# A change to a kernel

A Trainium2 kernel in raw Bass. Each change is traced through the code before it is run; then its result is given, and at the end why.

## The inputs

From the reference program:

~~~python
D_MODEL = 1024
BATCH = 1
SEQ = 256
DEPTH = 1
DEC_BATCH = 8
DEC_SEQ = 1
PAST_LEN = 2048
PAGE_SIZE = 128
HG_HEADS = 8
HG_KEY = 128
HG_VAL = D_MODEL // HG_HEADS
HG_KW = HG_HEADS * HG_KEY
HG_VW = HG_HEADS * HG_VAL
HG_CHUNK = 32
POOL_WINDOWS = (2, 4, 8, 16)
POOL_GROUPS = 4
POOL_W = D_MODEL
POOL_GW = POOL_W // POOL_GROUPS
POOL_BUF = 15
N_EXPERTS = 32
TOP_K = 4
D_FF = D_MODEL
SWIGLU_LIMIT = 7.0
SWIGLU_ALPHA = 1.702
MOE_BLOCK = 128
PLE_DIM = 256
EPS = 1e-6
IN_COLS = 2 * HG_KW + 2 * HG_VW + POOL_W + 2 * D_MODEL
kernel_name = "hgrn2_pool_gated_moe_ple_step"
_drawn_inputs = setup_inputs
def setup_inputs(seed: int = 0) -> dict:
    key = jax.random.key(seed)
    ks = iter(jax.random.split(key, 32))
    def nrm(shape, scale):
        return scale * jax.random.normal(next(ks), shape, jnp.float32)
    def gain(shape):
        return 1.0 + nrm(shape, 0.05)
    return {
        "x_prompt": nrm((BATCH, SEQ, D_MODEL), 1.0),
        "x_sample": nrm((DEC_BATCH, DEC_SEQ, D_MODEL), 1.0),
        "p_prompt": nrm((DEPTH, BATCH, SEQ, PLE_DIM), 1.0),
        "p_sample": nrm((DEPTH, DEC_BATCH, DEC_SEQ, PLE_DIM), 1.0),
        "state_hgrn": nrm((DEPTH, DEC_BATCH, HG_HEADS, HG_KEY, HG_VAL), 0.5),
        "state_pool": nrm((DEPTH, DEC_BATCH, POOL_BUF, POOL_W), 1.0),
        "g_mix": gain((DEPTH, D_MODEL)),
        "w_in": nrm((DEPTH, D_MODEL, IN_COLS), D_MODEL ** -0.5),
        "hg_lb_logits": nrm((DEPTH + 1, HG_KW), 0.1),
        "hg_norm": gain((DEPTH, HG_VAL)),
        "w_pool": nrm((DEPTH, POOL_GROUPS, POOL_GW, POOL_GW), POOL_GW ** -0.5),
        "pool_scale": gain((DEPTH, POOL_W)),
        "w_out": nrm((DEPTH, D_MODEL, D_MODEL), D_MODEL ** -0.5),
        "g_ffn": gain((DEPTH, D_MODEL)),
        "w_router": nrm((DEPTH, D_MODEL, N_EXPERTS), D_MODEL ** -0.5),
        "b_router": nrm((DEPTH, N_EXPERTS), 0.01),
        "w_gate": nrm((DEPTH, N_EXPERTS, D_MODEL, D_FF), D_MODEL ** -0.5),
        "b_gate": nrm((DEPTH, N_EXPERTS, D_FF), 0.01),
        "w_up": nrm((DEPTH, N_EXPERTS, D_MODEL, D_FF), D_MODEL ** -0.5),
        "b_up": nrm((DEPTH, N_EXPERTS, D_FF), 0.01),
        "w_down": nrm((DEPTH, N_EXPERTS, D_FF, D_MODEL), D_FF ** -0.5),
        "b_down": nrm((DEPTH, N_EXPERTS, D_MODEL), 0.01),
        "g_ple": gain((DEPTH, D_MODEL)),
        "w_ple_gate": nrm((DEPTH, D_MODEL, D_MODEL), D_MODEL ** -0.5),
        "w_ple_proj": nrm((DEPTH, PLE_DIM, D_MODEL), PLE_DIM ** -0.5),
        "g_final": gain((D_MODEL,)),
    }
def setup_inputs(seed=0):
    import zlib
    import numpy as np
    out = dict(_drawn_inputs(seed))
    spreads = {}
    factors = {'b_gate': 8.0, 'b_up': 8.0, 'b_down': 8.0, 'g_ple': 7.31}
    for name, (base, spread) in spreads.items():
        noise = np.random.default_rng([zlib.crc32(name.encode()), seed]).standard_normal(out[name].shape)
        drawn = base * np.exp(spread * noise) if base else spread * noise
        out[name] = __import__('jax').numpy.asarray(drawn.astype(out[name].dtype))
    for name, factor in factors.items():
        out[name] = (out[name] * factor).astype(out[name].dtype)
    return out
~~~

## The kernel

This version passes the check below. Parts that the changes do not touch are left out, as marked.

~~~python
from contextlib import ExitStack
import numpy as np
import concourse.bass as bass
from concourse import mybir
F32 = mybir.dt.float32
I32 = mybir.dt.int32
U32 = mybir.dt.uint32
ALU = mybir.AluOpType
ACT = mybir.ActivationFunctionType
AX_X = mybir.AxisListType.X
P = 128
D = 1024
SEQ = 256
NS = 8
# ... lines 15 to 47 left out
def bank_jobs():
# ... lines 49 to 83 left out
    jobs += [(("rank",), 4, "v"), (("wT",), 5, "a")]
# ... lines 85 to 93 left out
def build(nc, x_prompt, x_sample, p_prompt, p_sample, state_hgrn, state_pool, g_mix, w_in,
# ... lines 95 to 100 left out
    drain_count, before = {}, {}
    seen, last = {"a": 0, "v": 0}, {}
    for name, bank, e in jobs:
        seen[e] += 1
        drain_count[name] = seen[e]
        before[name] = last.get(bank)
        last[bank] = name
    with ExitStack() as ctx:
        def sem(name):
            return ctx.enter_context(nc.semaphore(name))
        arena = ctx.enter_context(nc.sbuf_tensor("arena", [P, 53208], F32))
        bank = [ctx.enter_context(nc.psum_tensor(f"bank{n}", [P, HALF], F32)) for n in range(8)]
# ... lines 113 to 132 left out
        before_t = view(take(P), P)
        ones = view(take(P), P)
# ... lines 135 to 239 left out
        s_dve = sem("vector_step")
        s_act = sem("scalar_step")
        s_const = sem("constants_ready")
        s_x = [sem(f"x_tile{t}_loaded") for t in range(NT)]
        s_w0 = [sem(f"quarter{n}_of_first_chunk_loaded") for n in range(4)]
        s_w = [sem(f"w_in_slot{n}_loaded") for n in range(NSLOT)]
        names = ("gmix pscale gffnr lbin hgn br wr wpool s0 wout bufrows bias bdown wproj gple gfin ptok").split()
        ld = {n: sem(f"{n}_loaded") for n in names}
        s_rows = sem("normalised_rows_ready")
        s_sumsq = sem("squares_summed")
        s_sqs = sem("squares_of_sample_rows_summed")
        s_osq = sem("sample_output_rms_ready")
        s_lb = sem("lower_bound_ready")
        s_lbe = sem("lower_bound_exponentials")
        s_sig = sem("sigmoid_in_sbuf")
        s_tfull = sem("tmp_filled")
        s_fdone = sem("forget_gate_ready")
        s_prep = sem("hgrn_vector_step")
        s_prepa = sem("hgrn_scalar_step")
        s_sczero = sem("score_buffer_zeroed")
        s_gsg = sem("output_gate_sigmoid")
        s_gaf = sem("merge_gate_applied")
        s_flat = sem("sample_output_normalised")
        s_qm = sem("sample_queries_ready")
        s_vrows = sem("sample_values_in_dram")
        s_spread = [sem(f"sample_values_spread_{n}") for n in range(3)]
        s_snew = sem("new_sample_state")
        s_decay = sem("sample_state_decayed")
        s_snst = sem("sample_state_stored")
        s_merged = sem("merged_slice_ready")
        s_rt = sem("router_vector_step")
        s_rta = sem("router_exponentials")
        s_oh = sem("token_selectors_ready")
        s_ohw = sem("weighted_selectors_ready")
        s_used = sem("granule_used")
        s_gr = [sem(f"granule{g}_loaded") for g in range(RING)]
        s_twin = [sem(f"two_places{g}_loaded") for g in range(RING // 2)]
        s_half = [sem(f"first_half_of_last_piece{n}_loaded") for n in range(2)]
        s_ple = [sem(f"embedding_gate_weights{g}_loaded") for g in range(4)]
        s_yh = sem("first_half_of_last_output_in_psum")
        s_yhs = sem("first_half_of_last_output_in_sbuf")
        s_xTk = sem("turned_slice_times_gain_ready")
        s_xTg = sem("turned_x_without_last_pair_times_gain")
        s_ust = sem("pooling_rows_stored")
        s_pooled = sem("pooled_rows_ready")
        s_gate = sem("gate_sums_ready")
        s_up = sem("up_sums_ready")
        s_uph = sem("first_half_of_last_up_sums_ready")
        s_gclip = sem("gate_clipped")
        s_gsig = sem("gate_sigmoid_ready")
        s_uclip = sem("up_clipped")
        s_actr = sem("activation_ready")
        s_xg = sem("gathered_rows_in_psum")
        s_xe = sem("expert_input_ready")
        s_cT = sem("combine_matrix_in_psum")
        s_c = sem("combine_matrix_ready")
        s_aT = sem("activation_transposed")
        s_aTs = sem("activation_transposed_in_sbuf")
        s_y = sem("expert_output_in_psum")
        s_ys = sem("expert_output_in_sbuf")
        s_mix = sem("combined_slice_in_psum")
        s_mixed = sem("combined_slice_added_to_turned_x")
        s_esel = sem("expert_selector_ready")
        s_xs = sem("sample_rows_in_four_row_groups")
# ... lines 304 to 309 stand in the diff
        s_end = sem("experts_done")
        s_stst = sem("prompt_state_stored")
        s_dloop = sem("vector_step_in_expert")
        s_sq3 = sem("squares_before_gate_summed")
        s_r3 = sem("rms_before_gate_ready")
        s_xfin = sem("x_final")
        s_sqf = sem("final_squares_summed")
        s_fin = sem("final_rms_ready")
        s_xog = sem("final_rows_times_gain")
        s_yout = sem("y_ready")
        s_yout_a = sem("first_half_of_last_tile_ready")
        s_kept = sem("old_pool_rows_stored")
        s_out = sem("outputs_stored")
        n_out = [0]
        def fill_done(ins, name):
            ins.then_inc(filled, 1)
        def wait_filled(eng, name):
            eng.wait_ge(filled, order[name] + 1)
        def wait_drained(eng, name):
            eng.wait_ge(drained[drainer[name]], drain_count[name])
        def drain_done(ins, name):
            ins.then_inc(drained[drainer[name]], 1)
        def job_bank(name):
            return bank[jobs[order[name]][1]]
        def lanes(t):
            return slice(0, TS[t])
        def toks(t):
            return slice(t * P, t * P + TS[t])
        def every_fourth(a):
            return a.rearrange("r (g p j) -> r g p j", g=2, j=4)
        def by_fours(a):
            return a.rearrange("r (g j p) -> r g p j", g=2, j=4)
        def half_by_fours(a):
            return a.rearrange("r (j p) -> r p j", j=4)
        def half_every_fourth(a):
            return a.rearrange("r (p j) -> r p j", j=4)
        def halves(h):
            return slice(h * HALF, (h + 1) * HALF)
        def pieces(t):
            return range(2 if t < 2 else 4)
        def cols(t, n):
            return halves(n) if t < 2 else slice(n * 256, (n + 1) * 256)
        def piece(name):
            _, t, n = name
            return job_bank(name)[:, :] if t < 2 else job_bank(name)[32 * n:32 * n + NS, 0:256]
        def gate_cols(t, n):
            return slice(256 + 256 * n, 512 + 256 * n) if t == 1 and n > 0 else cols(t, n)
        def gate_piece(r, t, n):
            return job_bank(("pg" + r, t, n))[:, 0:256] if t == 1 and n > 0 else piece(("pg" + r, t, n))
        last_use = [("q", 3), ("q", 7), ("f", 3), ("f", 7), ("v", "s", 3), ("v", 1, 1),
                    ("gT", 3), ("gT", 7), ("gaT", 3), ("gaT", 7)]
        rows_of = state_pool.rearrange("o b j d -> (o b j) d")
        o_jobs = [("o", t, half) for t in range(2) for half in range(2)]
        def turned_bank(name, dst, copy):
            _, t, half = name
            n = TS[t]
            ks_ = slice(4 * half, 4 * half + 4) if t < 2 else slice(0, KD)
            src = job_bank(name)[:, 0:(ks_.stop - ks_.start) * n].rearrange("p (k t) -> p k t", t=n)
            copy(name, dst[:, ks_, toks(t)], src)
        OPENING, STEADY = (2, 3, 6, 7), (0, 1, 6, 7)
        def nth(at_):
            return at_ - sum(n < at_ for n in early)
        def place_of(at_):
            return (nth(at_) + len(early)) % RING
# ... lines 374 to 377 left out
        def _(sp):
# ... lines 379 to 381 left out
            for c, (_, col) in enumerate(W_CHUNKS):
                if c >= NSLOT:
                    wait_filled(sp, last_use[c - NSLOT])
                for n in range(4 if c == 0 else 0):
                    ks_ = slice(2 * n, 2 * n + 2)
# ... lines 387 to 403 left out
            def load_twins(i, e, count):
                for at_ in range(count):
# ... lines 406 to 481 left out
        def _(pool):
# ... lines 483 to 490 left out
            step(pool.memset(ones, 1.0))
            step(pool.memset(eps, EPS))
            pool.memset(stat, 0.0).then_inc(s_const, 1)
            step(pool.memset(before_t, 1.0))
            step(pool.affine_select(out=before_t, in_=before_t, compare_op=ALU.is_gt, fill=0.0, base=0,
# ... lines 496 to 553 left out
            for r in range(4):
                rows = slice(r * NE, (r + 1) * NE)
# ... lines 556 to 560 left out
            for r in range(4):
                rows = slice(r * NE, (r + 1) * NE)
                step(pool.tensor_copy(esel[rows].rearrange("p (e c) -> p e c", e=2),
                                      ident[rows, r * NE:r * NE + 2].unsqueeze(2).to_broadcast([NE, 2, CAP])))
            for r in range(4):
                rows = slice(r * NE, (r + 1) * NE)
# ... lines 567 to 593 left out
        def _(pe):
# ... lines 595 to 597 left out
            def turn_half_rows(tag, src, t, half, n_used=0):
# ... lines 599 to 607 left out
                fill_done(ins, name)
# ... lines 609 to 626 left out
            def chunk_step(kind, n, k, signal=None):
                w = w_slot[chunk_no[(kind, n)] % NSLOT]
                for t in range(2):
# ... lines 630 to 634 left out
                    if k == KD - 1:
                        fill_done(ins, name)
# ... lines 637 to 642 left out
            def turned_blocks(tag, kind, blocks):
                for c in blocks:
# ... lines 645 to 650 left out
                    fill_done(ins, name)
            def sample_rows(kind, chunks):
# ... lines 653 to 658 left out
                for k in range(KD):
                    for j in range(4):
# ... lines 661 to 663 left out
                        if k == KD - 1:
                            fill_done(ins, (kind, "s", j))
# ... lines 666 to 672 left out
            fill_done(pe.transpose(bank[7][:, 0:33], lgin[0:33, :], ident[0:33, 0:33]), ("lb",))
# ... lines 674 to 681 left out
            for k in range(KD):
                pe.wait_ge(s_w0[k // 2], 16)
                for h in range(4):
                    ins = pe.matmul(job_bank(("q", h))[:, 0:T], w_slot[0][:, k, h * P:(h + 1) * P], hT[:, k, :],
                                    start=(k == 0), stop=(k == KD - 1))
                    if k == KD - 1:
                        fill_done(ins, ("q", h))
            for kind in ("q", "f"):
                for h in range(4 if kind == "q" else 0, H):
# ... lines 691 to 697 left out
                    fill_done(ins, (kind, h))
# ... lines 699 to 710 left out
            for h in range(H):
                ins = pe.matmul(bank[7][0:NS, 2 * P + h:2 * P + h + 1], qk_s[:, h, :], ones[:, 0:1],
                                start=True, stop=True)
            fill_done(ins, ("os",))
# ... lines 715 to 717 left out
            for t in range(2):
                for half in range(2):
# ... lines 720 to 725 left out
                    fill_done(ins, name)
            for t in range(2):
                for half in range(2):
# ... lines 729 to 732 left out
                    fill_done(ins, name)
# ... lines 734 to 737 left out
            def state_steps(t, half):
                for c in range(4):
                    begin(("dS", t, half, c))
                for j in range(4):
                    hh = slice((4 * half + j) * P, (4 * half + j + 1) * P)
                    for c in range(4):
                        rr = slice(CH * c, CH * c + CH)
                        ins = pe.matmul(job_bank(("dS", t, half, c))[:, j * P:(j + 1) * P], ktok[rr, t, hh],
                                        v[rr, t, hh], start=True, stop=True)
                        if j == 3:
                            fill_done(ins, ("dS", t, half, c))
# ... lines 749 to 753 left out
            for t in range(2):
                for half in range(2):
# ... lines 756 to 772 left out
                    fill_done(ins, name)
# ... lines 774 to 776 left out
            for half in range(2):
# ... lines 778 to 782 left out
                fill_done(ins, name)
# ... lines 784 to 793 left out
            fill_done(ins, ("bo",))
# ... lines 795 to 801 left out
            for c in range(KD):
# ... lines 803 to 809 left out
                fill_done(ins, name)
# ... lines 811 to 815 left out
            def product(tag, t, src, w, slices=KD):
                if t < 2:
                    for half in range(2):
# ... lines 819 to 822 left out
                                            start=(k == 0), stop=(k == slices - 1))
                            if t == 0 and half == 0 and k == 0:
                                ins.then_inc(s_used, 4)
                        fill_done(ins, name)
                else:
                    begin((tag, 2, 0))
                    for k in range(slices):
                        pe.wait_ge(s_merged, k + 1)
                        for n in pieces(t):
                            ins = pe.matmul(piece((tag, 2, n)), src[:, k, toks(2)],
                                            quarter(w, k, n), start=(k == 0), stop=(k == slices - 1))
                            if k == slices - 1:
                                fill_done(ins, (tag, 2, n))
            product("x1", 2, mT, wout)
            product("x1", 0, mT, wout)
            def merge_product(half, ks):
                name = ("x1", 1, half)
                for k in ks:
                    if k == 0:
                        begin(name)
                    ins = pe.matmul(job_bank(name)[:, :], mT[:, k, toks(1)], wout[:, k, halves(half)],
                                    start=(k == 0), stop=(k == KD - 1))
                    if k == KD - 1:
                        fill_done(ins, name)
            def turn_x(t, half, n_used=0):
                for n in pieces(t)[2 * half:2 * half + 2] if t == 2 else (half,):
                    wait_drained(pe, ("x1", t, n))
                name, n = ("xq", t, half), TS[t]
                begin(name)
                for j, k in enumerate(range(4 * half, 4 * half + 4) if t < 2 else range(KD)):
                    if t == 2 and k == 4:
                        wait_drained(pe, ("x1", 2, 3))
                    ins = pe.transpose(job_bank(name)[:, j * n:(j + 1) * n], x[0:n, t, k * P:(k + 1) * P],
                                       ident[0:n, 0:n])
                    if j == 0 and n_used:
                        ins.then_inc(s_used, n_used)
                fill_done(ins, name)
            def logits(out, t, ks):
                for k in ks:
                    for c in (0, 32, 64, 96)[:1 if t < 2 else 4]:
                        ins = pe.matmul(out[c:c + TS[t], t * NE:(t + 1) * NE], hT[:, k, toks(t)], wr[:, k, :],
                                        start=(k == 0), stop=(k == KD - 1), skip_group_check=True)
                return ins
            merge_product(0, range(4))
            turn_x(2, 0)
            turn_x(0, 0)
            turn_x(0, 1)
            merge_product(0, range(4, KD))
            pe.wait_ge(ld["wr"], 16)
            begin(("lg", 0))
            wait_drained(pe, ("xq", 2, 0))
            logits(bank[0], 2, range(KD))
            wait_drained(pe, ("xq", 0, 1))
            fill_done(logits(bank[0], 0, range(KD)), ("lg", 0))
            merge_product(1, range(KD))
            def rank(t, lhs, rows, s, start, stop):
                return pe.matmul(bank[4][rows, t * NE:(t + 1) * NE], lhs, msk[lanes(s), s, :], start=start, stop=stop,
                                 skip_group_check=True)
            def count(s, start, stop):
                return pe.matmul(bank[4][0:8, 3 * NE:4 * NE], ones[lanes(s), 0:8], msk[lanes(s), s, :], start=start,
                                 stop=stop, skip_group_check=True)
            turn_x(1, 0, 6)
            begin(("rank",))
            pe.wait_ge(s_rt, 1)
# ... lines 887 to 917 stand in the diff
                    rows = slice(32 * r, 32 * r + NS)
                    pe.matmul(bank[OPENING[r]][:, j * P:(j + 1) * P], x[rows, 2, j * P:(j + 1) * P], oh[rows, 2, :],
                              start=False, stop=False, skip_group_check=True, tile_position=(32 * r, 0))
            def turn_weights():
                pe.wait_ge(s_rt, 4)
                begin(("wT",))
                for t in range(NT):
                    for r in range(4):
                        ins = pe.matmul(bank[5][r * NE:(r + 1) * NE, toks(t)], wdn[lanes(t), t, :],
                                        ident[lanes(t), lanes(t)], start=True, stop=True, tile_position=(0, r * NE))
                fill_done(ins, ("wT",))
            def down_bias(k):
                rows = slice(k // 4 * NE, (k // 4 + 1) * NE)
                pe.matmul(bank[4 + k % 4][:, 0:T], bias_dd[rows, k % 4:HALF:4], wT[rows, :], start=True,
                          stop=False, skip_group_check=True, tile_position=(rows.start, 0))
            def turn_x1(k):
                for t in range(NT):
                    pe.matmul(bank[4 + k % 4][:, toks(t)], x[lanes(t), t, k * P:(k + 1) * P], ident[lanes(t), lanes(t)],
                              start=(t == 0), stop=False, skip_group_check=True)
            def turn_embeddings():
                pe.wait_ge(ld["ptok"], 32)
                for k in range(2):
                    begin(("pT", k))
                    for t in range(NT):
                        ins = pe.transpose(job_bank(("pT", k))[:, toks(t)], ptok[lanes(t), t, k * P:(k + 1) * P],
                                           ident[lanes(t), lanes(t)])
                    fill_done(ins, ("pT", k))
            def hp(one):
                return slice(CAP * one, CAP * one + CAP)
            def gather(ks, banks, signal=None, n_used=1):
                for k in ks:
                    for t in range(2):
                        ins = pe.matmul(bank[banks[k // 2]][:, (k % 2) * P:(k % 2 + 1) * P], x[:, t, k * P:(k + 1) * P], oh[:, t, :],
                                        start=(k % 2 == 0 and t == 0), stop=False, skip_group_check=True)
                        if signal and k == 0 and t == 0:
                            ins.then_inc(signal, n_used)
            def gather_samples(halves_, banks):
                for j in range(2):
                    for r in [r for half in halves_ for r in (2 * half, 2 * half + 1)]:
                        rows = slice(32 * r, 32 * r + NS)
                        ins = pe.matmul(bank[banks[r]][:, j * P:(j + 1) * P], x[rows, 2, j * P:(j + 1) * P], oh[rows, 2, :],
                                        start=False, stop=True, skip_group_check=True, tile_position=(32 * r, 0))
                        if j == 1 and r % 2 == 1:
                            ins.then_inc(s_xg, 1)
            def turn_half(out, src, c):
                for j in range(4):
                    k = 4 * c + j
                    ins = pe.transpose(out[c][:, j * P:(j + 1) * P], src[:, k * P:(k + 1) * P], ident)
                return ins
            def project(t, n):
                name = ("pp", t, n)
                begin(name)
                for k in range(2):
                    for j in ((n,) if t < 2 else range(4)):
                        ins = pe.matmul(piece(("pp", t, j)), pT[k][:, toks(t)], wproj[:, k, cols(t, j)],
                                        start=(k == 0), stop=(k == 1))
                        if k == 1:
                            fill_done(ins, ("pp", t, j))
            def pair(i0, n, opening=False, late=False, biased=False, last=False, project_tiles=False, alone=False, twins=False,
                     next_twins=False):
                i = i0 + n
                n_used = 2 if twins else 1
                def granules(m, g, n=n, twins=twins):
                    for one in range(2):
# ... lines 982 to 1025 left out
                                    k = 2 * g + j
                                    for one in range(2):
                                        ins = pe.matmul(out[c][hp(one), :],
                                                        src[:, k * P + CAP * one:k * P + CAP * one + CAP],
                                                        w[one][:, j, halves(c)], start=False, stop=(k == KD - 1))
                                        if c == 1 and j == 1 and one == 0:
                                            ins.then_inc(s_used, n_used)
                                if c == 0:
                                    ins.then_inc(s_uph, 1)
                            continue
                        halved = last and (m, g) == (2, 3)
                        if halved:
                            w = [gran[(2 * NGRAN * PER - 2 + one) % RING] for one in range(2)]
                            for one in range(2):
                                pe.wait_ge(s_half[one], 16)
                        else:
                            w = list(granules(m, g))
                        for j in range(2):
                            if halved and j == 1:
                                w = list(granules(m, g))
                            k = 2 * g + j
                            for c in range(2):
                                if halved and j == 1 and c == 1:
                                    ins.then_inc(s_yh, 1)
                                for one in range(2):
                                    ins = pe.matmul(out[c][hp(one), :],
                                                    src[:, k * P + CAP * one:k * P + CAP * one + CAP],
                                                    w[one][:, j, halves(c)], start=(first and k == 0),
                                                    stop=(k == KD - 1))
                                    if m == 1 and k == 0 and c == 0 and one == 0:
                                        ins.then_inc(s_used, n_used)
                                    if j == 1 and c == 1 and not (g == 3 and one == 1) and (g % 2 or not twins):
                                        ins.then_inc(s_used, n_used)
                    return ins
                def biases(n_esel):
                    pe.wait_ge(s_esel, n_esel)
                    for r in range(4):
                        rows = slice(r * NE, (r + 1) * NE)
                        pe.matmul((GATE + UP)[r][:, :], esel[rows], bias_gu[rows], start=(r >= 2), stop=False,
                                  skip_group_check=(r < 2), tile_position=(r * NE, 0))
                def turn_combination(out):
                    pe.wait_ge(s_ohw, i + 1)
                    for t in range(NT):
                        ins = pe.transpose(out[:, toks(t)], ohw[lanes(t), t, :], ident[lanes(t), lanes(t)])
                        if t == 0:
                            ins.then_inc(s_used, n_used)
                    ins.then_inc(s_cT, 1)
                def next_gate_steps():
                    for g in range(3):
                        if g != 1:
                            pe.wait_ge(s_xe, 2 * i + 3 + g // 2)
                        w = list(granules(0, g, n + 1, next_twins))
                        for j in range(2):
                            k = 2 * g + j
                            for c in range(2):
                                for one in range(2):
                                    ins = pe.matmul(GATE[c][hp(one), :],
                                                    xT_e[:, k * P + CAP * one:k * P + CAP * one + CAP],
                                                    w[one][:, j, halves(c)], start=(k == 0), stop=False)
                                    if j == 1 and c == 1 and (g % 2 or not next_twins):
                                        ins.then_inc(s_used, 2 if next_twins else 1)
                if opening:
                    for name in (("lg", 0), ("lg", 1), ("xq", 0, 0), ("x1", 1, 0), ("xq", 2, 0)):
                        wait_drained(pe, name)
# ... lines 1090 to 1095 stand in the diff
                    pe.wait_ge(s_mixed, 8 * (i + 1))
                    products(0, GATE, xT_e, True, range(3))
                    biases(i + 1)
                products(0, GATE, xT_e, False, range(3, 4)).then_inc(s_gate, 1)
                products(1, UP, xT_e, False).then_inc(s_up, 1)
                if not last:
                    if project_tiles:
                        wait_drained(pe, ("pp", 2, 3))
                    if late:
                        wait_drained(pe, ("pT", 1))
                    pe.wait_ge(s_oh, i + 2)
                    pe.wait_ge(s_gclip, i + 1)
                    pe.wait_ge(s_mixed, 8 * (i + 1))
                    gather(range(KD), STEADY, s_used, n_used)
                else:
                    turn_combination(bank[7])
                if project_tiles:
                    wait_drained(pe, ("pp", 1, 1))
                for c in range(2):
                    pe.wait_ge(s_actr, 2 * i + c + 1)
                    turn_half(AT, act_sb, c).then_inc(s_aT, 1)
                if not last:
                    gather_samples(range(2), STEADY)
                y = GATE if last else UP
                products(2, y, actT, True).then_inc(s_y, 1)
                if not last:
                    turn_combination(bank[4])
                def mix(ks, banks):
                    for k in ks:
                        out = bank[banks[k]][:, 0:T]
                        if late:
                            turn_x1(k)
                        if biased:
                            down_bias(k)
                        pe.matmul(out, y_sb[:, k * P:(k + 1) * P], comb, start=not (late or biased), stop=True,
                                  skip_group_check=True).then_inc(s_mix, 1)
                if last:
                    pe.wait_ge(s_c, i + 1)
                    pe.wait_ge(s_yhs, 1)
                    mix(range(4), (2, 3, 4, 5, 6, 7, 0, 1))
                    pe.wait_ge(s_ys, 2 * i + 2)
                    mix(range(4, KD), (2, 3, 4, 5, 6, 7, 0, 1))
                    finish("")
                else:
                    if alone:
                        pe.wait_ge(s_xe, 2 * i + 4)
                    else:
                        next_gate_steps()
                    pe.wait_ge(s_ys, 2 * i + 2)
                    pe.wait_ge(s_c, i + 1)
                    if opening:
                        for name in (("wT",), ("rank",)):
                            wait_drained(pe, name)
                    if biased:
                        pe.wait_ge(ld["bdown"], 64)
                    mix(range(4), (4, 5, 6, 7))
                    for k in range(4, KD):
                        pe.wait_ge(s_mixed, 8 * (i + 1) + k - 3)
                        mix((k,), (4, 5, 6, 7, 4, 5, 6, 7))
                    if not alone:
                        biases(i + 2)
            def finish(r):
                blocks = NBLK if r else 1
                def turn_back(t):
                    pe.wait_ge(s_mixed, 8 * (blocks * PAIRS + 1))
                    for half in range(2):
# ... lines 1162 to 1165 left out
                        fill_done(ins, name)
                def gate(t, half):
                    name = ("pg" + r, t, half)
                    begin(name)
                    for k in range(KD):
                        for n in ((half,) if t < 2 else range(4)):
                            ins = pe.matmul(gate_piece(r, t, n), xT[:, k, toks(t)], gran[k // 2][:, k % 2, gate_cols(t, n)],
                                            start=(k == 0), stop=(k == KD - 1))
                            if k == KD - 1:
                                fill_done(ins, ("pg" + r, t, n))
                def first_gate(ks):
                    for k in ks:
# ... lines 1178 to 1182 left out
                        for half in range(2):
# ... lines 1184 to 1189 left out
                            if k == KD - 1:
                                fill_done(ins, name)
# ... lines 1192 to 1231 left out
        def _(act):
# ... lines 1233 to 1248 left out
            def squares(scratch, count, tiles=range(NT)):
                for t in tiles:
                    if count == 0:
# ... lines 1252 to 1254 left out
                    s = stat[lanes(t), 4 * count + t:4 * count + t + 1]
# ... lines 1256 to 1349 left out
            for t in range(2):
                for half in range(2):
# ... lines 1352 to 1357 left out
                    for j in range(4):
                        hh = slice(j * P, (j + 1) * P)
# ... lines 1360 to 1429 left out
            def finish(r):
# ... lines 1431 to 1443 left out
                def sum_final(t, n, c):
                    w = gate_cols(t, n) if t < 2 else slice(0, D)
# ... lines 1446 to 1495 left out
        def _(dve):
# ... lines 1497 to 1525 left out
            for t, half in ((0, 1), (2, 0), (1, 1)):
                name, n = ("hT", t, half), TS[t]
                ks_ = slice(4 * half, 4 * half + 4) if t < 2 else slice(0, KD)
# ... lines 1529 to 1590 left out
            for j in range(4):
                for a in range(2):
                    hh = slice((2 * j + a) * P, (2 * j + a + 1) * P)
# ... lines 1594 to 1617 left out
            def head_norm(t, half):
# ... lines 1619 to 1622 left out
                for j in range(4):
                    hh = slice((4 * half + j) * P, (4 * half + j + 1) * P)
# ... lines 1625 to 1657 left out
            for g, w in enumerate(WINDOWS):
                two, src, shift = slice(2 * g, 2 * g + 2), uT[:, 2 * g:2 * g + 2], 1
# ... lines 1660 to 1673 left out
            for g, w in enumerate(WINDOWS):
                two = slice(2 * g, 2 * g + 2)
# ... lines 1676 to 1681 left out
            for t in range(2):
                for half in range(2):
                    name, four = ("oT", t, half), slice(4 * half, 4 * half + 4)
# ... lines 1685 to 1730 left out
                dve.tensor_tensor(by_expert(ohw), by_expert(oh), weight, ALU.mult).then_inc(s_ohw, 1)
            def select_experts(i):
                mine = eis[:, bass.ds(2 * i, 2)].unsqueeze(2).to_broadcast([P, 2, CAP])
                dve.tensor_copy(esel.rearrange("p (e c) -> p e c", e=2), mine).then_inc(s_esel, 1)
            def turned_x1(t, half):
                name, n = ("xq", t, half), TS[t]
                ks_ = slice(4 * half, 4 * half + 4) if t < 2 else slice(0, KD)
                k4 = ks_.stop - ks_.start
                wait_filled(dve, name)
                drain_done(dve.tensor_tensor(hT[:, ks_, toks(t)], job_bank(name)[:, 0:k4 * n].rearrange(
                    "p (k t) -> p k t", t=n), gffn_4[:, ks_].unsqueeze(2).to_broadcast([P, k4, n]), ALU.mult), name)
            experts = iota[:, 0:NE].unsqueeze(1).to_broadcast([P, TOPK, NE])
            def choose(tiles):
                for t in tiles:
                    ins = dve.max(top[:, t, :], lg[:, t, :])
                step(ins)
                for t in tiles:
                    ins = dve.max_index(topi[:, t, :], top[:, t, :], lg[:, t, :])
                step(ins)
                for t in tiles:
                    ins = dve.tensor_copy(topf[:, t, :], topi[:, t, :])
                step(ins)
                for t in tiles:
                    ins = dve.tensor_tensor(hit[:, t], experts, topf[:, t, 0:TOPK].unsqueeze(2).to_broadcast(
                        [P, TOPK, NE]), ALU.is_equal)
                step(ins)
                for t in tiles:
                    ins = dve.tensor_reduce(msk[:, t, :], hit[:, t].rearrange("p k e -> p e k"), AX_X, ALU.add)
                ins.then_inc(s_rt, 1)
            def logits(c, t):
                rows = slice(c, c + TS[t])
                return dve.scalar_tensor_tensor(lg[rows, t, :], job_bank(("lg", t % 2))[rows, t * NE:(t + 1) * NE],
                                                rinv[rows, t:t + 1], br_b[rows], ALU.mult, ALU.add)
            step(dve.memset(lg[:, 2, :], 0.0))
            turned_x1(2, 0)
            turned_x1(0, 0)
            turned_x1(0, 1)
            step(root(0))
            add_to_x("x1", 1, (0,))
            dve.wait_ge(ld["br"], 16)
            wait_filled(dve, ("lg", 0))
            for c in (0, 32, 64, 96):
                logits(c, 2)
            drain_done(logits(0, 0), ("lg", 0))
            wait_drained(dve, ("lg", 0))
            choose((2, 0))
            add_to_x("x1", 1, (1,))
            turned_x1(1, 0)
            def slots_of(b, tiles=slice(0, NT)):
                return dve.scalar_tensor_tensor(slot_tab[:, tiles, b * NE:(b + 1) * NE],
                                                bank[4][:, 0:NT * NE].rearrange("p (t e) -> p t e", t=NT)[:, tiles],
                                                FAR - CAP * b, msk[:, tiles], ALU.add, ALU.mult)
            turned_x1(1, 1)
            dve.wait_ge(s_rank2, 1)
            step(slots_of(0, slice(0, NT, 2)))
            select_first((0,), s_oh2)
            root(1).then_inc(s_rinv, 1)
            wait_filled(dve, ("lg", 1))
            dve.wait_ge(s_rinv, 1)
            drain_done(logits(0, 1), ("lg", 1))
            wait_drained(dve, ("lg", 1))
            choose((1,))
            select_first((2,), s_oh2)
            dve.tensor_tensor(exw, top[:, :, 0:TOPK], top[:, :, 0:1].to_broadcast([P, NT, TOPK]), ALU.subtract)\
               .then_inc(s_rt, 1)
# ... lines 1796 to 1802 stand in the diff
                dve.wait_ge(s_xg, c + 1)
                for n in range(2):
                    ks_ = slice(4 * c + 2 * n, 4 * c + 2 * n + 2)
                    ins = dve.tensor_tensor(xT_e[:, ks_.start * P:ks_.stop * P].rearrange("p (k c) -> p k c", k=2),
                                            bank[OPENING[2 * c + n]][:, 0:2 * P].rearrange("p (k c) -> p k c", k=2),
                                            gffn_4[:, ks_].unsqueeze(2).to_broadcast([P, 2, P]), ALU.mult)
                ins.then_inc(s_xe, 1)
            first_rows_in(0)
            first_rows_in(1)
            dve.wait_ge(s_rta, 1)
            step(dve.tensor_reduce(ssum, exw, AX_X, ALU.add))
            step(dve.reciprocal(rsum, ssum))
# ... lines 1815 to 1820 stand in the diff
            drain_done(dve.tensor_scalar(flag, stat[0:1, 16:17], CAP + 0.5, None, ALU.is_gt), ("rank",))
            dve.memset(wt_tab[:, :, NBLK * NE:NTAB], 0.0)
            dve.wait_ge(s_rt, 4)
            step(dve.tensor_tensor(wt_tab[:, :, 0:NBLK * NE].rearrange("p t (b e) -> p t b e", e=NE),
                                   wdn.unsqueeze(2).to_broadcast([P, NT, NBLK, NE]),
                                   rms.unsqueeze(2).unsqueeze(3).to_broadcast([P, NT, NBLK, NE]), ALU.mult))
            def pair(i, first=False, last=False):
                dve.wait_ge(s_xg, 2 * i + 2)
                weigh_tokens(i)
                dve.wait_ge(s_ohw, i + 1)
                if not last:
                    select_tokens(i + 1)
                dve.wait_ge(s_gate, i + 1)
                for c in range(2):
                    ins = dve.tensor_scalar(g_sb[:, halves(c)], bank[c][:, :], LIMIT, None, ALU.min)
                ins.then_inc(s_gclip, 1)
                dve.wait_ge(s_gsig, i + 1)
                dve.tensor_tensor(g_sb, g_sb, sig_sb, ALU.mult).then_inc(s_dloop, 1)
                if first:
                    wait_drained(dve, ("wT",))
                    dve.memset(stat[:, 20:21], 0.0).then_inc(s_mixed, 8)
                    dve.wait_ge(s_esel, 1)
                def clip_up(c):
                    dve.tensor_scalar(u_sb[:, halves(c)], bank[2 + c][:, :], LIMIT, -LIMIT, ALU.min, ALU.max).then_inc(s_uclip, 1)
                def activate(c):
                    dve.wait_ge(s_uclip, 2 * i + c + 1)
                    dve.scalar_tensor_tensor(by_fours(act_sb)[:, c], every_fourth(u_sb)[:, c], 1.0, every_fourth(g_sb)[:, c],
                                             ALU.add, ALU.mult).then_inc(s_actr, 1)
                if last:
                    dve.wait_ge(s_dloop, i + 1)
                    dve.wait_ge(s_uph, 1)
                    clip_up(0)
                    activate(0)
                    dve.wait_ge(s_up, i + 1)
                    clip_up(1)
                    activate(1)
                else:
                    dve.wait_ge(s_up, i + 1)
                    clip_up(0)
                    clip_up(1)
                    dve.wait_ge(s_dloop, i + 1)
                    activate(0)
                    activate(1)
                if not last:
                    select_experts(i + 1)
                for c in range(2):
                    dve.wait_ge(s_aT, 2 * i + c + 1)
                    dve.tensor_copy(actT[:, halves(c)], bank[4 + c][:, :]).then_inc(s_aTs, 1)
                dve.wait_ge(s_y, i + 1)
                dve.tensor_copy(half_by_fours(y_sb[:, halves(1)]), half_every_fourth(bank[1 if last else 3][:, :])).then_inc(s_ys, 2 if last else 1)
                if last:
                    for k in range(KD):
                        src = bank[(2 + k) % 8][:, 0:T]
                        dve.wait_ge(s_mix, 8 * i + k + 1)
                        dve.wait_ge(s_xTg, k + 1)
                        dve.scalar_tensor_tensor(xT[:, k, :], src, gple[:, k:k + 1], xT[:, k, :], ALU.mult, ALU.add)\
                           .then_inc(s_xTk, 1)
                        dve.tensor_tensor(xt[:, k, :], src, xt[:, k, :], ALU.add).then_inc(s_mixed, 1)
                    finish("")
                else:
                    for k in range(KD):
                        src = bank[4 + k % 4][:, 0:T]
                        dve.wait_ge(s_mix, 8 * i + k + 1)
                        if first:
                            ins = dve.tensor_copy(xt[:, k, :], src)
                        else:
# ... lines 1887 to 1889 left out
            def finish(r):
# ... lines 1891 to 1916 left out
                final(2, slice(0, D), 3)
                scale(0, slice(0, D), 13)
                scale(2, slice(0, D), 14)
# ... lines 1920 to 1957 left out
~~~

## The check

Each version is built for the chip and then run in the instruction-level simulator with its race detector on. The run must end, and the outputs must be finite and agree with the reference within bounds. A version can fail by a data race, a semaphore race, a deadlock, NaN or inf, wrong values, a read of memory that it has not written, or a refusal by the build. The simulator fills memory that was never written with NaN and refuses most reads of bytes that still belong to an earlier tile.

## Change 1, to the kernel above

~~~diff
--- before.py
+++ after.py
@@ -304,6 +304,7 @@
         s_regrouped = sem("rows_of_x_regrouped_by_fours")
         s_sel = sem("tokens_of_experts_found")
         s_rank2 = sem("ranks_of_first_tile_and_samples_in_psum")
+        s_rank1 = sem("second_tile_ranked")
         s_oh2 = sem("first_selectors_of_first_tile_and_samples_ready")
         s_rinv = sem("rms_of_last_tile_ready")
         s_early = {n: sem(f"early_piece{n}_loaded") for n in early}
@@ -887,31 +888,29 @@
             rank(0, before_t, slice(0, P), 0, True, True)
             rank(2, ones, slice(0, P), 0, False, False)
             for c in (0, 32, 64, 96):
-                rank(2, before_t[0:NS, 0:NS], slice(c, c + NS), 2, False, True)
+                ins = rank(2, before_t[0:NS, 0:NS], slice(c, c + NS), 2, False, True)
+            ins.then_inc(s_rank2, 1)
             turn_x(1, 1)
-            rank(1, ones, slice(0, P), 0, False, False)
-            rank(1, ones[0:NS, :], slice(0, P), 2, False, False)
-            count(0, False, False)
-            count(2, False, False).then_inc(s_rank2, 1)
             begin(("lg", 1))
             wait_drained(pe, ("xq", 1, 0))
             logits(bank[1], 1, range(4))
             wait_drained(pe, ("xq", 1, 1))
             fill_done(logits(bank[1], 1, range(4, KD)), ("lg", 1))
+            pe.wait_ge(s_oh2, 1)
+            rank(1, ones, slice(0, P), 0, False, False)
+            rank(1, ones[0:NS, :], slice(0, P), 2, False, False)
             GATE, UP, AT = bank[0:2], bank[2:4], bank[4:6]
             def first_gather(t, ks):
                 for k in ks:
                     ins = pe.matmul(bank[OPENING[k // 2]][:, (k % 2) * P:(k % 2 + 1) * P], x[:, t, k * P:(k + 1) * P],
                                     oh[:, t, :], start=(k % 2 == 0 and t == 0), stop=(t == 1), skip_group_check=True)
                 return ins
-            pe.wait_ge(s_oh2, 1)
             pe.wait_ge(s_xs, 1)
             for name in (("xq", 0, 0), ("x1", 1, 0)):
                 wait_drained(pe, name)
             first_gather(0, range(KD))
             pe.wait_ge(s_rt, 2)
-            rank(1, before_t, slice(0, P), 1, False, True)
-            fill_done(count(1, False, True), ("rank",))
+            rank(1, before_t, slice(0, P), 1, False, True).then_inc(s_rank1, 1)
             pe.wait_ge(s_oh2, 2)
             for j in range(2):
                 for r in range(4):
@@ -1090,6 +1089,9 @@
                     pe.wait_ge(ld["bias"], 64)
                     pe.wait_ge(s_xe, 1)
                     products(0, GATE, xT_e, True, range(3))
+                    count(0, False, False)
+                    count(2, False, False)
+                    fill_done(count(1, False, True), ("rank",))
                     biases(i + 1)
                 elif alone:
                     pe.wait_ge(s_xe, 2 * i + 1)
@@ -1796,7 +1798,7 @@
             one_hot = [P, NT, TOPK, NE]
             dve.wait_ge(s_rt, 2)
             dve.memset(slot_tab[:, :, NBLK * NE:NTAB], 0.0)
-            wait_filled(dve, ("rank",))
+            dve.wait_ge(s_rank1, 1)
             step(slots_of(0, slice(1, 2)))
             select_first((1,), s_oh)
             def first_rows_in(c):
@@ -1815,6 +1817,7 @@
             step(dve.tensor_tensor(exw, exw, rsum.to_broadcast([P, NT, TOPK]), ALU.mult))
             step(dve.tensor_tensor(hit, hit, exw.unsqueeze(3).to_broadcast(one_hot), ALU.mult))
             dve.tensor_reduce(wdn, hit.rearrange("p t k e -> p t e k"), AX_X, ALU.add).then_inc(s_rt, 1)
+            wait_filled(dve, ("rank",))
             for b in range(1, NBLK):
                 slots_of(b)
             step(dve.tensor_reduce(stat[0:8, 16:17], bank[4][0:8, 3 * NE:4 * NE], AX_X, ALU.max))
~~~

### Trace

1. Hunks in order.
 - New semaphore `s_rank1`.
 - PE: `s_rank2` moves from `count(2)` to the last `rank(2, before_t...)`. The two `ones` matmuls into bank 4 columns 32:64 move behind lg 1 and `s_oh2`. `wait_ge(s_oh2, 1)` moves up. `rank(1, before_t)` signals `s_rank1`. All `count` calls leave this place.
 - PE opening pair: `count(0)`, `count(2)`, `count(1)` stand after three gate steps, and the last one fills job `rank`.
 - DVE: tile 1 slots wait on `s_rank1`.
 - DVE: `wait_filled(dve, ("rank",))` stands after `wdn`, before `slots_of(b)` for b from 1.

2. New semaphore: it is incremented once by `rank(1, before_t, ...)` and waited at 1. No second increment exists in the printed lines. The printed list holds fewer names plus short lists than the 256 on the core, of which some are reserved, though some lengths are hidden.

3. Bank 4, first part. `rank(0, before_t, slice(0, P), 0, True, True)` writes columns 0:32 on 128 partitions with start. By the PSUM page of the Trainium skill this clears the bits of the whole 2 KiB bank in all four quadrants, then sets those of columns 0:32. `rank(2, ones, ...)` finds columns 64:96 clear and overwrites. The four sample matmuls, rows 0:8, 32:40, 64:72, 96:104, add. The increment sits on c=96. Does it cover the earlier five? Matmuls complete in program order (TensorE page), so yes.

4. DVE's first read. After `wait_ge(s_rank2, 1)` it runs `slots_of(0, slice(0, NT, 2))`, whose access pattern picks tiles 0 and 2, columns 0:32 and 64:96. Both are written on all 128 partitions. Columns 32:64, not yet written, are outside the pattern.

5. Can PE write bank 4 during that read? The next PE work is `turn_x(1, 1)` and lg 1 in bank 1, then `pe.wait_ge(s_oh2, 1)`. `s_oh2` comes from `select_first((0,), s_oh2)`, after `step(slots_of(...))`. The body of `step` is left out; it is the kernel's wait between dependent DVE instructions, and the selectors depend on the table. So the `ones` matmuls follow the read. The bank of xq 1 1 is not printed, but that job's position relative to the open rank job is unchanged.

6. Is there a cycle through the earlier `s_oh2` wait? DVE must reach `select_first((0,))` without anything PE issues after that wait. DVE needs xq 1 0, xq 1 1 and `s_rank2`, all issued before it. PE's lg 1 needs drains of xq 1 0 and xq 1 1, which stand before DVE's `s_rank2` wait. DVE then waits for lg 1, already filled ahead of the PE wait. No loop.

7. Tile 1 ranks. `rank(1, ones, ..., 0)` on columns 32:64: bits clear since step 3, so overwrite. `rank(1, ones[0:NS, :], ..., 2)` adds. `msk` tiles 0 and 2 were ready at `s_rt` 1. While these run, DVE's `choose((1,))` writes `msk[:, 1]`, different bytes. After `wait_ge(s_rt, 2)`, `rank(1, before_t, ..., 1)` adds tile 1. The `s_rt` values are 1 from `choose((2, 0))`, 2 from `choose((1,))`, 3 from `exw`, 4 from `wdn`, so 2 means tile 1 is present. The sum equals the old one.

8. DVE then waits `s_rank1` and reads columns 32:64. What PE writes next in the printed lines: sample gathers in banks 2, 3, 6, 7, then the opening pair. Bank 4 is next touched by `count(0)`, behind `pe.wait_ge(s_xe, 1)`. `s_xe` comes from `first_rows_in(0)`, which stands after `step(slots_of(0, slice(1, 2)))` and `select_first((1,), s_oh)`. The tile 1 read is finished by then, so there is no bank conflict.

9. Counts. Output is `bank[4][0:8, 96:128]`. Bits in quadrant 0 for those columns are still clear: the ranks set only 0:96, and the printed gate products go to banks 0 and 1. `count(0)` overwrites, `count(2)` and `count(1)` add. Operands: `msk` is still read later by `slots_of(b)`, so it is live; DVE's writes in the meantime go to `hit`, `exw`, `ssum`, `rsum`, `wdn`. `wdn` cannot overlay `msk`, since `slots_of(b)` read `msk` after `wdn` in the former order as well. `ones` is its own `take(P)`; no printed line writes it after its memset.

10. Does DVE touch bank 4 while the counts run? From `first_rows_in` to `wdn` it reads banks 2, 3, 6, 7 and SBUF. `wait_filled(dve, ("rank",))` stands before `slots_of(b)` and the `tensor_reduce` of columns 96:128. Every later bank 4 reader is behind it.

11. Deadlock at the moved fill. PE reaches the counts after `products(0, GATE, xT_e, True, range(3))`, which may need `s_xe` 2 for the second half. `first_rows_in(1)` gives it ahead of the DVE wait. Granule loads depend on `s_used`, not on the rank drain, in the printed lines. `s_rt` 4 is also given before the DVE wait, so `turn_weights` can proceed wherever it is called. `biases` waits `s_esel` 1; DVE's own `select_experts` comes only at i+1, so the first increment is the opening Pool setup's, in hidden lines.

12. Fill order: `filled` is one counter and `order[name] + 1` assumes fills in job order: rank, then wT. Is `turn_weights` called before the counts? Printed opening lines do not call it; its call is in lines left out, perhaps inside `products`. If it stood in gate steps 0 to 2, the wT fill would satisfy DVE's rank wait early. It needs `s_rt` 4, which DVE gives five operations after `first_rows_in(1)`; an up-product place is natural, but the line is unseen. Other fills between lg 1 and rank: `first_gather` and the sample gathers have none.

13. Drain order: rank's drain on DVE stays after lg 1 and before any pair drain. Before bank 4 is reused as AT, `turn_half` waits `s_actr`, issued by DVE in `pair`, after the `flag` instruction, which reads only `stat`; the bank reader before it is the stepped `tensor_reduce`. `mix` also waits for the rank drain.

14. Different row tiles in one bank: `count(2)` has K=8 between K=128 matmuls, all starting at row 0. This is the same mix as in the ranks and uses no other row position. `biases` uses row positions 0 to 96 but writes banks 0 to 3. Operands are legal: fp32, PSUM output from partition 0.

15. Weighing. Every new ordering closes on a printed wait. The riskiest new access is the late `count` write into bank 4 against the DVE read of tile 1 ranks, closed by `pe.wait_ge(s_xe, 1)`. The remaining doubt is the unseen place of `turn_weights` against the shared `filled` count, which would surface as a race. The forecast is a pass.

Verdict before the run: it passes the check (chance of passing: 82 in 100).

### Result

The version passed the check. It also gave the right result on a Trainium2 chip.

## Why change 1 passed

A near version failed with a data race:

~~~text
PsumBankConflict: PSUM bank conflict (core 0): PE WRITE(bank4) and the earlier DVE READ(bank4) both use PSUM bank 4, partitions 0-31, and nothing orders them: the earlier instruction is DVE instruction #353 and engine PE is only synchronized with DVE instructions through #344.
Prior Instruction I-6603 : DVE TensorScalarPtr out=[dt.float32@arena_set+28304:[[53208, 128], [162, 3], [1, 32]]] in=[dt.float32@bank4_set:[[512, 128], [1, 96]], 3840, dt.float32@arena_set+50720:[[53208, 128], [1, 96]]] op0=AluOpType.add reverse0=False op1=AluOpType.mult reverse1=False apply_transpose=False is_tensor_scalar_addr=False is_scalar_tensor_tensor=True is_tensor_tensor_scan=False negate_second_output=False 
[cut]
~~~

From that version to this one:

~~~diff
--- before.py
+++ after.py
@@ -1818,7 +1818,7 @@
             step(dve.tensor_tensor(hit, hit, exw.unsqueeze(3).to_broadcast(one_hot), ALU.mult))
             dve.tensor_reduce(wdn, hit.rearrange("p t k e -> p t e k"), AX_X, ALU.add).then_inc(s_rt, 1)
+            wait_filled(dve, ("rank",))
             for b in range(1, NBLK):
                 slots_of(b)
-            wait_filled(dve, ("rank",))
             step(dve.tensor_reduce(stat[0:8, 16:17], bank[4][0:8, 3 * NE:4 * NE], AX_X, ALU.max))
             drain_done(dve.tensor_scalar(flag, stat[0:1, 16:17], CAP + 0.5, None, ALU.is_gt), ("rank",))
~~~

The delicate place is bank 4 at the end of DVE's routing work. The change moves the three `count` matmuls behind `pe.wait_ge(s_xe, 1)`, so they may run while DVE computes the expert weights. For b from 1, `slots_of(b)` has no tile argument and reads `bank[4][:, 0:NT * NE]`, 96 columns on 128 partitions. The counts write other columns, 96:128, on partitions 0:8, but the Trainium skill (PSUM page) makes any two engines in one bank and quadrant at once a collision, even at disjoint columns. The semaphore `s_rank1` covers only the rank matmuls. What orders the counts before these reads is `wait_filled(dve, ("rank",))`, now ahead of `for b in range(1, NBLK)`; the fill sits on `count(1, False, True)`.

The near version has that wait after the loop, ahead of only the `tensor_reduce`. Its message shows a DVE read of bank4 with `[[512, 128], [1, 96]]`, the shape of a whole `slots_of(b)`, against a PE write in partitions 0-31, with PE synchronised only through DVE #344 while the read is #353. The PE instruction is not named; a `count` is likely. The earlier tile 1 read is kept apart by `s_xe`, which follows it.

The trace in hindsight. The forecast was right. Step 10 decided it: the rank wait "stands before `slots_of(b)`" and every later bank 4 reader is behind it, which is exactly what the near version lacks. Step 15 ranked the tile 1 read as the riskiest access, though the near run broke at the `slots_of(b)` reads that step 10 had closed. Steps 5 and 8 rested on the left-out bodies of `step` and `select_first`, step 11 on the hidden Pool setup, and step 12 left the place of `turn_weights` open. The passing run settles that doubt about the `filled` order for the simulator's check; the separate chip run also gave the right result.

To carry over. When PE writes into a PSUM bank are moved later, list every other engine's access to that bank and quadrant after the old place, disjoint columns included, and check each one against each moved write: it waits for that write, or is finished before PE is released to it.
